# A change to a kernel

A Trainium2 kernel in raw Bass. Each change is traced through the code before it is run; then its result is given, and at the end why.

## The inputs

From the reference program:

~~~python
D_MODEL = 1024
BATCH = 1
SEQ = 512
DEPTH = 1
HEAD_DIM = 64
N_BRANCHES = 4
BRANCH_WIDTH = D_MODEL // 4
A_HEADS = BRANCH_WIDTH // HEAD_DIM
A_PATTERNS = ((128, 1), (512, 4), (2048, 16))
A_BLOCK = 128
B_HEADS = BRANCH_WIDTH // HEAD_DIM
B_LATENT = D_MODEL // 16
IDX_HEADS = 8
IDX_DIM = 32
TOPK_MAX = 256
TOPK_DIV = 4
Q_BLOCK = 128
C_HEADS = 4
C_KEY_DIM = 32
C_VAL_DIM = BRANCH_WIDTH // C_HEADS
C_GATE_RANK = 16
C_GATE_TAU = 16.0
C_CHUNK = 64
D_HEADS = 4
D_HEAD_SIZE = BRANCH_WIDTH // D_HEADS
D_DECAY_RANK = 16
D_ICLR_RANK = 16
D_GATE_RANK = 32
D_GN_EPS = 64e-5
D_IN_WIDTH = 3 * BRANCH_WIDTH + D_DECAY_RANK + D_ICLR_RANK + D_GATE_RANK
RPB_BUCKETS = 32
RPB_MAX_DIST = 2048
RPB_HEADS = A_HEADS + B_HEADS
MOE_GROUPS = 4
MOE_PER_GROUP = 8
MOE_EXPERTS = MOE_GROUPS * MOE_PER_GROUP
MOE_TOPK = 2
MOE_HIDDEN = 256
DN_ALPHA = (2 * DEPTH) ** 0.25
DN_BETA = (8 * DEPTH) ** -0.25
LN_EPS = 1e-5
IN_WIDTH = sum(w for _, w in IN_SPLITS)
DEPTH_2 = 2
GRID_W = 64
def setup_inputs(seed=0):
    out = dict(first_inputs(seed))
    for name, value in second_inputs(seed + 1).items():
        if name != "x":
            out[name + "_2"] = value
    return out
def setup_inputs(seed=0):
    import zlib
    import numpy as np
    out = dict(_drawn_inputs(seed))
    spreads = {}
    factors = {'b_kv_gain': 3.473,
     'c_norm_gain': 3.212,
     'd_w2': 3.517,
     'd_a0': 3.596,
     'd_k_k': 8.0,
     'd_k_a': 3.297,
     'd_gn_w': 4.162,
     'd_gn_b': 8.0,
     'router_g_bias': 6.278,
     'router_e_bias': 6.493,
     'norm_mem_g_2': 8.0,
     'ret_norm_g_2': 6.73,
     'pool_scale_2': 4.256,
     'na_q_norm_g_2': 8.0,
     'na_k_norm_g_2': 8.0,
     'na_rpb_2': 56.615,
     'mem_q_norm_g_2': 8.0,
     'mem_k_norm_g_2': 8.0,
     'norm_ffn_g_2': 2.965}
    for name, (base, spread) in spreads.items():
        noise = np.random.default_rng([zlib.crc32(name.encode()), seed]).standard_normal(out[name].shape)
        drawn = base * np.exp(spread * noise) if base else spread * noise
        out[name] = __import__('jax').numpy.asarray(drawn.astype(out[name].dtype))
    for name, factor in factors.items():
        out[name] = (out[name] * factor).astype(out[name].dtype)
    return out
~~~

## The kernel

This version passes the check below. Parts that the changes do not touch are left out, as marked.

~~~python
import math
from contextlib import ExitStack, contextmanager
import numpy as np
import concourse.bass as bass
from concourse import mybir
F32 = mybir.dt.float32
F32R = mybir.dt.float32r
ALU = mybir.AluOpType
ACT = mybir.ActivationFunctionType
AX = mybir.AxisListType
SEQ, D, FF, LAYERS, EXPERTS = 512, 1024, 2816, 2, 32
KT = D // 128
CHUNK = 2048
SLOTS = 2
# ... lines 15 to 17 left out
STRIP = 896
# ... lines 19 to 24 left out
ROWS = 128
OVERFLOW = 2 * SEQ // (ROWS + 1)
BLOCKS = EXPERTS + OVERFLOW
# ... lines 28 to 53 left out
        self.engine, self.sem, self.n = engine, sem, 0
# ... lines 55 to 58 left out
class Stream:
    def __init__(self, nc, ctx, dram):
        self.dram = dram
        self.raw = ctx.enter_context(nc.sbuf_tensor("w_raw", [128, SLOTS, CHUNK], F32))
# ... lines 63 to 89 left out
    def divide(self, pool):
        for c in range(self.n_split, self.to_split):
# ... lines 92 to 98 left out
            pool.tensor_tensor(self.lo[:, s, :], self.raw[:, s, :], self.hi[:, s, :].bitcast(F32),
                               ALU.subtract).then_inc(self.split, 1)
        self.n_split = self.to_split
    def round(self, act, c):
# ... lines 103 to 106 left out
        act.activation(self.hi[:, s, :], self.raw[:, s, :], ACT.Copy).then_inc(self.rounded, 1)
    def subtract(self, engine, upto=None):
        upto = self.to_split if upto is None else upto
        for c in range(self.n_split, upto):
            s = c % SLOTS
            engine.wait_ge(self.rounded, self.turn + (c + 1))
            engine.tensor_tensor(self.lo[:, s, :], self.raw[:, s, :], self.hi[:, s, :].bitcast(F32),
                                 ALU.subtract).then_inc(self.split, 1)
# ... lines 115 to 144 left out
class EarlyGates:
    def __init__(self, k, nc, ctx, first_chunk, tiles, banks, out):
        self.k, self.first, self.tiles, self.banks, self.out = k, first_chunk, tiles, banks, out
        self.loaded = [ctx.enter_context(nc.semaphore(f"gate_w_loaded{s}")) for s in range(2)]
        self.x_in = ctx.enter_context(nc.semaphore("gate_x_in"))
        self.made = ctx.enter_context(nc.semaphore("gate_made"))
        self.copied = ctx.enter_context(nc.semaphore("gate_copied"))
        self.stored = [ctx.enter_context(nc.semaphore(f"gate_stored{s}")) for s in range(2)]
        self.blocks = self.n_copied = self.n_stored = 0
    def load(self, sp, chunk):
        sp.dma_start(self.k.ws.raw[:, chunk % 2, :], self.k.ws.dram[self.first + chunk, :, :]).then_inc(
# ... lines 156 to 176 left out
    def copy(self, act, n):
        for j in range(self.n_copied, self.n_copied + n):
            act.wait_ge(self.made, j + 1)
            if j >= 2:
                act.wait_ge(self.stored[j % 2], 16 * (j // 2))
            act.activation(self.rows[:, j % 2, :], self.k.bank[self.banks[j]][:, :], ACT.Copy).then_inc(self.copied, 1)
        self.n_copied += n
    def move(self, sp, n):
        for j in range(self.n_stored, self.n_stored + n):
            sp.wait_ge(self.copied, j + 1)
            sp.dma_start(self.out[j, :, :], self.rows[:, j % 2, :]).then_inc(self.stored[j % 2], 16)
# ... lines 188 to 200 left out
def stage(k, *names, drained=False):
    nc = k.nc
    with ExitStack() as ctx:
        sems = [ctx.enter_context(nc.semaphore(n)) for n in names]
        with nc.Block(no_gpsimd_drain=not drained) as block:
            yield (block, *sems)
        for s in sems:
            nc.sync.sem_clear(s)
        nc.all_engine_barrier()
# ... lines 210 to 222 left out
def split_start(k):
    names = ("zeroed", "consts_in", "x_in", "rounded_x", "split_x")
    def scalar(act, zeroed, consts_in, x_in, rounded_x, split_x):
# ... lines 226 to 228 left out
        for t in range(KT):
            act.activation(k.xh[:, t, :], k.res[:, t, :], ACT.Copy).then_inc(rounded_x, 1)
# ... lines 231 to 241 left out
    def vector(dve, zeroed, consts_in, x_in, rounded_x, split_x):
# ... lines 243 to 249 left out
        for t in range(KT):
            dve.wait_ge(rounded_x, t + 1)
            dve.tensor_tensor(k.xl[:, t, :], k.res[:, t, :], k.xh[:, t, :].bitcast(F32), ALU.subtract).then_inc(
# ... lines 253 to 326 left out
def norm_programs(k, src, gain, bias, eps, mean, buffers, hi=None, lo=None, out=None, n=SEQ, loads=()):
# ... lines 328 to 349 left out
    def scalar(act, summed, mean_ready, centred, squared, square_used, log_ready, rstd_ready, scaled,
# ... lines 351 to 358 left out
        act.activation(rstd, k.bank[1][:, 0:n], ACT.Ln, scale=1.0 / D, bias=eps).then_inc(log_ready, 1)
# ... lines 360 to 368 left out
    def vector(dve, summed, mean_ready, centred, squared, square_used, log_ready, rstd_ready, scaled,
               rounded, tile_done, order, loads_in):
        if mean:
            dve.wait_ge(summed, 1)
            dve.tensor_scalar(mu, k.bank[0][:, 0:n], 1.0 / D, None, ALU.mult).then_inc(mean_ready, 1)
            dve.wait_ge(mean_ready, 1)
            for t in range(KT):
                dve.tensor_tensor(cent[:, t, :], src[:, t, :], mu, ALU.subtract).then_inc(centred, 1)
# ... lines 377 to 401 left out
def scale_programs(k, gain, buffer, loads=()):
# ... lines 403 to 419 left out
    def vector(dve, scaled, rounded, tile_done, loads_in):
        for i in range(KT + 1):
# ... lines 422 to 429 left out
            dve.scalar_tensor_tensor(k.xl[:, t, :], buffer[:, t % 3, :], gain(t), k.xh[:, t, :].bitcast(F32), ALU.mult,
                                     ALU.subtract).then_inc(tile_done, 1)
# ... lines 432 to 442 left out
def merge(k, scale_residual, x_dram=None, early=(), early_dram=None, eps=None):
    ws = k.ws
    late = [u for u in range(4 * KT) if u not in early]
    with memory(k, yh=("r", KT, SEQ), yl=("r", KT, SEQ), mh=("r", KT, SEQ), ml=("r", KT, SEQ), sig=(2, SEQ),
# ... lines 447 to 451 left out
        with stage(k, "gate_ready", "sigmoid_ready", "branch_ready", "banks_free", "branch_rounded", "merge_order",
# ... lines 453 to 488 left out
            def _(act):
# ... lines 490 to 496 left out
                for t in range(KT):
                    act.activation(yh[:, t, :], k.yb[:, t, :], ACT.Copy).then_inc(rounded, 1)
# ... lines 499 to 514 left out
            def _(dve):
# ... lines 516 to 518 left out
                for t in range(KT):
                    dve.wait_ge(rounded, t + 1)
                    dve.tensor_tensor(yl[:, t, :], k.yb[:, t, :], yh[:, t, :].bitcast(F32), ALU.subtract).then_inc(
                        branch_split, 1)
                for dt in range(KT):
# ... lines 524 to 535 left out
                    dve.tensor_tensor(ml[:, dt, :], part[:, 0, :], mh[:, dt, :].bitcast(F32), ALU.subtract).then_inc(
# ... lines 537 to 547 left out
def product_programs(k, tiles_in, hi, lo, scale_residual, eps, sq, banks):
    names = ("product_ready", "product_added", "squared", "square_used", "summed", "log_ready", "rstd_ready")
    ws = k.ws
    bank, sum_bank = [k.bank[b] for b in banks[0:2]], k.bank[banks[2]]
# ... lines 552 to 568 left out
    def scalar(act, product_ready, product_added, squared, square_used, summed, log_ready, rstd_ready):
# ... lines 570 to 576 left out
        act.activation(k.rstd, sum_bank[:, :], ACT.Ln, scale=1.0 / D, bias=eps).then_inc(log_ready, 1)
# ... lines 578 to 610 left out
def attention(k, units, outs, probt, strip_loads=(), gates=None, kept=None):
# ... lines 612 to 615 left out
    with memory(k, att_p=(6, SEQ), att_s=(6, 4)) as (prob, small), \
# ... lines 617 to 637 left out
        def _(pe):
            for s in range(steps + 3):
# ... lines 640 to 653 left out
                if 0 <= s - 2 < steps:
                    for v in (2 * s - 4, 2 * s - 3):
                        pe.wait_ge(probs_ready, v + 1)
                        if v >= 2:
                            pe.wait_ge(turned_copied, v - 1)
# ... lines 659 to 661 left out
                        last.then_inc(turned, 1)
                w = s - 3
                if w >= 0:
                    pe.wait_ge(turned_copied, 2 * w + 2)
# ... lines 666 to 679 left out
        def _(act):
            if kept:
                act.preload_act_table_set("natural_log_exp_and_others")
                for p in range(2):
                    act.activation(kept["work"][:, p, :], kept["rows"][p], ACT.Square).then_inc(kept_squared, 1)
            for s in range(steps + 4):
# ... lines 686 to 698 left out
                if 0 <= s - 2 < steps:
                    for v in (2 * s - 4, 2 * s - 3):
                        n = units[v]["n"]
                        act.wait_ge(turned, v + 1)
                        if s >= 4:
                            act.wait_ge(unit_done, s - 3)
                        act.activation(probt[:, v % 4, 0:n], turn_bank(v)[:, 0:n], ACT.Copy).then_inc(turned_copied, 1)
                w = s - 4
                if w >= 0 and w % 4 == 3:
                    act.wait_ge(unit_done, w + 1)
                    act.activation(outs[w // 4], out_bank(w // 4)[:, :], ACT.Copy).then_inc(out_copied, 1)
# ... lines 710 to 712 left out
        def _(dve):
            step = Order(dve, order)
            for s in range(steps + 1):
# ... lines 716 to 719 left out
                    step(dve.tensor_tensor(y, y, kept["work"][:, p, :], ALU.mult))
                    step(dve.scalar_tensor_tensor(y, y, kept["gain"](p), kept["gate"](p), ALU.mult, ALU.mult))
                if s < steps:
                    for i in (2 * s, 2 * s + 1):
# ... lines 724 to 726 left out
                        if i >= 6:
                            dve.wait_ge(turned, i - 5)
# ... lines 729 to 768 left out
def head_norm(k, jobs, gates=None):
# ... lines 770 to 812 left out
def turn(k, jobs):
    with stage(k, "turned", "turned_copied") as (block, turned, turned_copied):
        @block.tensor
        def _(pe):
            for i, (_, srcs) in enumerate(jobs):
                if i >= 2:
                    pe.wait_ge(turned_copied, i - 1)
                for j, s in enumerate(srcs):
                    last = pe.transpose(k.bank[i % 2][:, 128 * j:128 * j + 128], s, const(k, "ident"))
                last.then_inc(turned, 1)
        @block.vector
        def _(dve):
            for i, (out, srcs) in enumerate(jobs):
                dve.wait_ge(turned, i + 1)
                dve.tensor_copy(out, k.bank[i % 2][:, 0:128 * len(srcs)]).then_inc(turned_copied, 1)
# ... lines 828 to 942 left out
def mixer_c(k, pj, cv):
# ... lines 944 to 946 left out
    with memory(k, cum=(SEQ,), dec=(8,), e_tmp=(SEQ,), qd=(SEQ,), ki=(SEQ,), ku=(SEQ,), kut=(4, 128), att=(4, 4, 128),
                st=(8, 256)) as (cum, dec, tmp, qd, ki, ku, kut, att, st):
        with stage(k, "gate_ready", "abs_ready", "exp_ready", "log_ready", "cum_ready", "decays_ready",
# ... lines 950 to 973 left out
            def _(dve):
# ... lines 975 to 987 left out
                dve.tensor_tensor(chunked(tmp[:, :]), last, chunked(cum[:, :]), ALU.subtract).then_inc(cum_ready, 1)
# ... lines 989 to 996 left out
        with stage(k, "att_ready", "att_masked", "update_ready", "silu_ready", "states_ready", "out_ready",
# ... lines 998 to 1031 left out
            def _(dve):
# ... lines 1033 to 1042 left out
                mask = const(k, "gla_mask").rearrange("p (a t) -> p a t", a=1).to_broadcast([128, 4, 128])
# ... lines 1044 to 1058 left out
def mixer_d(k, pj, av, cv):
# ... lines 1060 to 1065 left out
    lg, cw, ic, ga = wk[0:2], wk[2:4], wk[4:6], wk[6:8]
    kk, bonus = rs[0:2], rs[2:4]
    at, bt = rs[4:6], rs[6:8]
# ... lines 1069 to 1073 left out
    with memory(k, tl=(SEQ,), zs=(2, 4)) as (tl, zs):
# ... lines 1075 to 1092 left out
        with stage(k, "inner_ready", "low_ready", "sigmoids_ready", "gates_copied", "vector_order") as (
                block, inner_ready, low_ready, sigmoids_ready, gates_copied, order):
            @block.scalar
            def _(act):
                act.activation(tl[0:16, :], low[0:16, :], ACT.Tanh).then_inc(inner_ready, 1)
                act.activation(tl[32:48, :], low[32:48, :], ACT.Copy).then_inc(inner_ready, 1)
                act.activation(tl[64:96, :], low[64:96, :], ACT.Sigmoid).then_inc(inner_ready, 1)
                act.wait_ge(low_ready, 6)
                for p in range(2):
                    act.activation(lg[p], k.bank[p][:, :], ACT.Sigmoid, bias=p1("w0", p)).then_inc(sigmoids_ready, 1)
# ... lines 1103 to 1131 left out
        with stage(k, "squared", "summed", "norm_ready", "exponent_ready", "exps_ready", "exps_used",
# ... lines 1133 to 1148 left out
            def _(act):
# ... lines 1150 to 1155 left out
                for p in range(2):
# ... lines 1157 to 1159 left out
                    act.activation(e_a, lg[p], ACT.Exp).then_inc(exps_ready, 1)
# ... lines 1161 to 1164 left out
            def _(dve):
# ... lines 1166 to 1174 left out
                for p in range(2):
# ... lines 1176 to 1181 left out
                    dve.tensor_tensor(c, c, mid, ALU.subtract).then_inc(exponent_ready, 1)
                    dve.wait_ge(exponent_ready, 3 * p + 2)
                    dve.tensor_tensor(lg[p], cw[p], lg[p], ALU.subtract).then_inc(exponent_ready, 1)
# ... lines 1185 to 1225 left out
def delta_chunks(k, at, bt, kt, rt, vt, btt, ktt, zs, free):
    SETS, LAG = 15, 3
    four = lambda ap: ap.rearrange("p (h t) -> p h t", h=4)
    wide = lambda name, n: const(k, name).rearrange("p (a t) -> p a t", a=1).to_broadcast([128, n, 128])
# ... lines 1230 to 1237 left out
    before = lambda c, n: SETS * (c // 2) + n
# ... lines 1239 to 1416 left out
def moe(k, gain1, bias1, gain2, bias2):
# ... lines 1418 to 1420 left out
    assert ws.n_loaded == c0 and ws.n_split == c0 and ws.blocks == 16 * c0
    ws.skipped, ws.limit = EARLY_CHUNKS + EXPERTS * MOE_CHUNKS, None
    ws.plan(0)
    ws.to_load = c0 + SLOTS
    ident, ones, up, numbers = const(k, "ident"), const(k, "ones"), const(k, "up"), const(k, "count")
    route_bias = k.mats1[:, 512:548]
# ... lines 1427 to 1450 stand in the diff
                             (nrm[:, 0:2, :], nrm[:, 0:3, :], nrm[:, 3, :], nrm[:, 4, :], nrm[:, 5:13, :]),
                             out=k.res)[1]
        flat = lambda t, a: t[:, 4 * a:4 * a + 4, :].rearrange("p a n -> p (a n)")
        g_raw = [ws.raw[:, 0, :], ws.raw[:, 1, :], raw[:, 0, :], raw[:, 1, :]]
# ... lines 1455 to 1464 stand in the diff
        small = [work[:, 5 * D + 256 * s:5 * D + 256 * s + 256] for s in range(6)]
        silu, mid, hid = small[0:2], small[2:4], small[4:6]
        first_y = [raw[:, 2, 0:D], raw[:, 2, D:2 * D], x_rows[0], x_rows[1]]
        second_y = [raw[:, 0, 0:D], raw[:, 0, D:2 * D], raw[:, 1, 0:D], raw[:, 1, D:2 * D]]
        row_hot = [work[:, 3 * D + 128 * n:3 * D + 128 * n + 128] for n in range(8)]
        block_hot = [work[:, 4 * D + BLOCKS * n:4 * D + BLOCKS * n + BLOCKS] for n in range(8)]
        squares = [work[:, D * n:D * n + D].rearrange("p (t n) -> p t n", n=128) for n in (2, 3)]
# ... lines 1472 to 1474 left out
        def _(sp):
# ... lines 1476 to 1479 left out
            def load_g(b):
                for part in range(2):
                    c = 2 * b + part
                    if c >= 4:
                        sp.wait_ge(g_split, c - 3)
                    sp.dma_start(g_raw[c % 4], weights(b, part)).then_inc(g_loaded[c % 4], 16)
            def load_d(b):
                if b >= 3:
                    sp.wait_ge(y_ready, 2 * b - 4)
                elif b:
                    sp.wait_ge(rows_turned, 8)
                sp.dma_start(d_raw[b % 3], weights(b, 2)).then_inc(d_loaded[b % 3], 16)
            sp.dma_start(router[:, :, :], k.dram["router"]).then_inc(router_in, 16)
# ... lines 1493 to 1495 left out
            for q in range(4):
                sp.wait_ge(rows_out, 2 * q + 2)
                sp.dma_start(k.rows_dram[128 * q:128 * q + 128, :], xtm[:, q, :]).then_inc(rows_stored, 16)
# ... lines 1499 to 1504 left out
            overflow = [sp.value_load(extra[0:1, b:b + 1], min_val=0, max_val=EXPERTS - 1) for b in range(OVERFLOW)]
            for b in range(EXPERTS, BLOCKS):
                load_g(b)
                load_d(b)
            sp.wait_ge(g_split, 2 * BLOCKS)
            ws.load(sp)
            for s in range(2):
                sp.wait_ge(scattered[s], 16 * ((BLOCKS + 1 - s) // 2))
# ... lines 1513 to 1521 left out
        def _(pool):
            def gather(b):
                if b < 3:
                    if b == 0:
                        pool.wait_ge(x_cleared, 1)
# ... lines 1527 to 1530 left out
                pool.indirect_dma_start(x_rows[b % 3], None, k.rows_dram,
                                        bass.IndirectOffsetOnAxis(ids[:, 0, b:b + 1], 0), bounds_check=SEQ - 1,
                                        oob_is_err=False).then_inc(gathered[b % 3], 16)
            def scatter(b):
                pool.wait_ge(y_low, b + 1)
                pool.wait_ge(y_high, b + 1)
                pool.indirect_dma_start(k.picked_dram, bass.IndirectOffsetOnAxis(ids[:, 1, b:b + 1], 0),
                                        y_rows[b % 2], None, bounds_check=2 * SEQ - 1,
                                        oob_is_err=False).then_inc(scattered[b % 2], 16)
# ... lines 1540 to 1547 left out
        def _(pe):
            norm["tensor_start"](pe, *norm_sems)
            pe.wait_ge(router_in, 16)
            for t in range(KT):
                norm["tensor"](pe, t, *norm_sems)
                for q in range(4):
                    last = pe.matmul(k.bank[4 + q][:, 0:36], k.res[:, t, tile(q)], router[:, t, :], start=t == 0,
# ... lines 1555 to 1563 left out
            for q in range(4):
                for r in range(q):
                    pe.matmul(k.bank[0][:, 32 * q:32 * q + 32], ones, mask[:, r, :], start=r == 0, stop=False)
                pe.matmul(k.bank[0][:, 32 * q:32 * q + 32], up, mask[:, q, :], start=q == 0, stop=True)
            for q in range(4):
                last = pe.matmul(k.bank[1][:, 0:32], ones, mask[:, q, :], start=q == 0, stop=q == 3)
            last.then_inc(ranks_ready, 1)
            pe.wait_ge(places_ready, 2)
            for n in range(8):
                last = pe.matmul(k.bank[4][:, 0:BLOCKS], row_hot[n], block_hot[n], start=n == 0, stop=n == 7)
            last.then_inc(slots_ready, 1)
            def gate_up(b):
                out = k.bank[b % 2][:, :]
                for t in range(KT):
                    c = 2 * b + t // 4
                    if t % 4 == 0:
                        pe.wait_ge(g_split, c + 1)
                        pe.wait_ge(x_split, c + 1)
                    hi, lo = (g[c % 4][:, 512 * (t % 4):512 * (t % 4) + 512] for g in (g_hi, g_lo))
                    xh, xl = gh[:, b % 2, tile(t)], gl[:, b % 2, tile(t)]
# ... lines 1584 to 1586 left out
                    if t == 3:
                        last.then_inc(g_used, 1)
                last.then_inc(hidden_ready, 1)
            def turn_rows(b):
                pe.wait_ge(gathered[b % 3], 16 * (b // 3 + 1))
                for half in range(2):
                    for t in range(4):
                        last = pe.transpose(k.bank[2 + half][:, tile(t)], x_rows[b % 3][:, tile(4 * half + t)], ident)
                    last.then_inc(x_turned, 1)
            def down(b):
                pe.wait_ge(turned_copied, b + 1)
                pe.wait_ge(d_loaded[b % 3], 16 * (b // 3 + 1))
# ... lines 1599 to 1606 stand in the diff
                    last.then_inc(y_ready, 1)
            def turn_hidden(b):
                pe.wait_ge(mixed, b + 1)
                for u in range(2):
                    last = pe.transpose(k.bank[6][:, tile(u)], mid[b % 2][:, tile(u)], ident)
                last.then_inc(turned, 1)
            turn_rows(0)
            for b in range(BLOCKS):
                gate_up(b)
                if b + 1 < BLOCKS:
# ... lines 1617 to 1620 left out
            down(BLOCKS - 1)
# ... lines 1622 to 1628 left out
            for q in range(4):
                pe.wait_ge(normed, q + 1)
                if q == 0:
                    pe.wait_ge(y_low, BLOCKS)
                    pe.wait_ge(y_high, BLOCKS)
                for t in range(KT):
                    last = pe.transpose(k.bank[2 * q + t // 4][:, tile(t % 4)], xtm[:, q, tile(t)], ident)
# ... lines 1636 to 1641 left out
        def _(act):
            def rounds(c):
                act.wait_ge(g_loaded[c % 4], 16 * (c // 4 + 1))
                if c >= 4:
                    if c % 2:
                        act.wait_ge(hidden_ready, (c - 4) // 2 + 1)
                    else:
                        act.wait_ge(g_used, (c - 4) // 2 + 1)
                act.activation(g_hi[c % 4], g_raw[c % 4], ACT.Copy).then_inc(g_rounded, 1)
            def rows_back(n):
                act.wait_ge(rows_turned, n + 1)
                act.activation(xtm[:, n // 2, halves[n % 2]], k.bank[2 + n % 2][:, :], ACT.Copy).then_inc(rows_out, 1)
            def round_rows(b):
                for half in range(2):
                    act.wait_ge(x_turned, 2 * b + half + 1)
# ... lines 1657 to 1662 stand in the diff
                    act.wait_ge(scattered[b % 2], 16 * (b // 2))
                act.activation(y_rows[b % 2][:, 0:SEQ], k.bank[4][:, :], ACT.Copy).then_inc(y_low, 1)
            rounds(0)
            rounds(1)
            norm["scalar"](act, *norm_sems)
            for n in range(3):
                rows_back(n)
            act.wait_ge(best_ready, 1)
            act.activation(m[:, :, 4:8], lg[:, :, 0:4], ACT.Exp).then_inc(exp_ready, 1)
# ... lines 1672 to 1676 left out
            rounds(3)
            round_rows(0)
            for b in range(BLOCKS):
                act.wait_ge(hidden_ready, b + 1)
                act.activation(silu[b % 2], k.bank[b % 2][:, 0:256], ACT.Silu).then_inc(silu_ready, 1)
                if b + 1 < BLOCKS:
# ... lines 1683 to 1691 stand in the diff
                for t in range(4):
                    last = act.activation(k.res[:, t, tile(q)], k.bank[2 * q][:, tile(t)], ACT.Identity, scale=gain2(t),
                                          bias=bias2(t))
                last.then_inc(res_ready, 1)
                act.wait_ge(res_ready, q + 1)
                act.wait_ge(res_ready2, q + 1)
# ... lines 1698 to 1701 left out
            for q in range(4):
                mean, rstd, shift = moments[:, q, 0:1], moments[:, q, 2:3], moments[:, q, 3:4]
                act.wait_ge(summed_y, q + 1)
                act.activation(rstd, moments[:, q, 1:2], ACT.Ln, bias=k.eps[:, 4:5]).then_inc(rstd_done, 1)
# ... lines 1706 to 1708 left out
                act.activation(shift, mean, ACT.Copy, scale=rstd).then_inc(rstd_done, 1)
                act.wait_ge(rstd_done, 4 * q + 3)
                act.activation(shift, shift, ACT.Copy, scale=-1.0).then_inc(rstd_done, 1)
                act.wait_ge(rstd_done, 4 * q + 4)
                act.activation(xtm[:, q, :], xtm[:, q, :], ACT.Identity, scale=rstd, bias=shift).then_inc(normed, 1)
# ... lines 1714 to 1717 left out
            act.activation(k.rstd, k.bank[0][:, :], ACT.Ln, scale=1.0 / D, bias=k.eps[:, 1:2]).then_inc(log_ready, 1)
# ... lines 1719 to 1721 left out
        def _(dve):
            norm["vector"](dve, *norm_sems)
            dve.wait_ge(norm_sems[norm_names.index("tile_done")], KT)
            dve.memset(work[:, 0:3 * D], 0.0).then_inc(x_cleared, 1)
            step = Order(dve, order)
            bc = lambda ap, n: ap.to_broadcast([128, 4, n])
            hots = [hot[:, 0, :, :], hot[:, 1, :, :]]
            dve.wait_ge(logits_ready, 1)
            for q in range(4):
                step(dve.tensor_tensor(lg[:, q, :], k.bank[4 + q][:, 0:36], route_bias, ALU.add))
            step(dve.tensor_reduce(m[:, :, 0:1], lg[:, :, 0:4], AX.X, ALU.max))
            step(dve.tensor_tensor(pick[:, :, :], lg[:, :, 0:4], bc(m[:, :, 0:1], 4), ALU.is_equal))
            dve.tensor_tensor(lg[:, :, 0:4], lg[:, :, 0:4], bc(m[:, :, 0:1], 4), ALU.subtract).then_inc(best_ready, 1)
            step(dve.tensor_tensor(pick[:, :, :], pick[:, :, :], four("rank8")[:, :, 0:4], ALU.mult))
            step(dve.tensor_reduce(m[:, :, 1:2], pick[:, :, :], AX.X, ALU.max))
            step(dve.tensor_tensor(pick[:, :, :], pick[:, :, :], bc(m[:, :, 1:2], 4), ALU.is_equal))
# ... lines 1738 to 1740 left out
            spread = pick[:, :, :].rearrange("p q (g a) -> p (q g) a", a=1).to_broadcast([128, 16, 8])
# ... lines 1742 to 1755 left out
            dve.tensor_tensor(mask[:, :, :], hots[0], hots[1], ALU.add).then_inc(mask_ready, 1)
            dve.tensor_tensor(m[:, :, 3:4], m[:, :, 1:2], m[:, :, 0:1], ALU.subtract).then_inc(best_ready, 1)
# ... lines 1758 to 1793 left out
            step(dve.tensor_tensor(ob, ob, ex, ALU.subtract))
# ... lines 1795 to 1798 left out
            dve.tensor_tensor(work[:, 3 * D:4 * D].rearrange("p (b e) -> p b e", e=128), first(128), spread8(row, 128),
                              ALU.is_equal).then_inc(places_ready, 1)
            held = work[:, 4 * D:4 * D + 8 * BLOCKS].rearrange("p (b e) -> p b e", e=BLOCKS)
            step(dve.tensor_tensor(held, first(BLOCKS), spread8(blk, BLOCKS), ALU.is_equal))
            dve.tensor_tensor(held, held, spread8(const(k, "ids"), BLOCKS), ALU.mult).then_inc(places_ready, 1)
            dve.wait_ge(slots_ready, 1)
            step(dve.tensor_scalar(slot[:, 0, :], k.bank[4][:, 0:BLOCKS], float(NOWHERE), None, ALU.add))
            step(dve.tensor_copy(ids[:, 1, :], slot[:, 0, :]))
            step(dve.tensor_scalar(slot[:, 1, :], slot[:, 0, :], float(SEQ), -float(SEQ), ALU.is_ge, ALU.mult))
            step(dve.tensor_tensor(slot[:, 1, :], slot[:, 1, :], slot[:, 0, :], ALU.add))
            dve.tensor_copy(ids[:, 0, :], slot[:, 1, :]).then_inc(ids_ready, 1)
            def split(c):
                dve.wait_ge(g_rounded, c + 1)
                dve.tensor_tensor(g_lo[c % 4], g_raw[c % 4], g_hi[c % 4].bitcast(F32), ALU.subtract).then_inc(
                    g_split, 1)
            def split_rows(b):
                for half in range(2):
                    dve.wait_ge(x_rounded, 2 * b + half + 1)
                    dve.tensor_tensor(gl[:, b % 2, halves[half]], k.bank[2 + half][:, :],
                                      gh[:, b % 2, halves[half]].bitcast(F32), ALU.subtract).then_inc(x_split, 1)
            def y_out_high(b):
                dve.wait_ge(y_ready, 2 * b + 2)
                if b >= 2:
                    dve.wait_ge(scattered[b % 2], 16 * (b // 2))
                dve.tensor_copy(y_rows[b % 2][:, SEQ:D], k.bank[5][:, :]).then_inc(y_high, 1)
# ... lines 1824 to 1827 left out
            split(3)
            for b in range(BLOCKS):
                dve.wait_ge(silu_ready, b + 1)
                dve.tensor_tensor(mid[b % 2], silu[b % 2], k.bank[b % 2][:, 256:512], ALU.mult).then_inc(mixed, 1)
                if b + 1 < BLOCKS:
                    split_rows(b + 1)
# ... lines 1834 to 1844 stand in the diff
                for t in range(4, KT):
                    last = dve.tensor_scalar(k.res[:, t, tile(q)], k.bank[2 * q + 1][:, tile(t - 4)], gain2(t), bias2(t),
                                             ALU.mult, ALU.add)
                last.then_inc(res_ready2, 1)
            for q in range(4):
                x = xtm[:, q, :]
# ... lines 1851 to 1853 left out
                for half in range(2):
                    step(dve.bn_stats(stats[:, q, 6 * half:6 * half + 6], xtm[:, q, halves[half]]))
                dve.bn_aggr(moments[:, q, 0:2], stats[:, q, :]).then_inc(summed_y, 1)
# ... lines 1857 to 1859 left out
def prepare(k, i, par, eps, pj, rv, nv, mk, mv, work, lgam, bias_dram):
# ... lines 1861 to 1867 left out
    at = 2 * SEQ + 2 * STRIP
    sq, r = k.yb[:, 0:2, :], k.yb[:, 2:4, :]
    cos, sin, turned = (k.yb[:, j, :] for j in (4, 5, 6))
# ... lines 1871 to 1876 left out
    decays = decay_strips(k, pj, work)
    with memory(k, made=(2, 512), tab=(60,), region=(4 * n_pad,), memh=("r", KT, 256),
                meml=("r", KT, 256)) as (made, tab, region, memh, meml):
        scaled = work[:, 0:3 * SEQ].rearrange("p (a n) -> p a n", n=SEQ)
# ... lines 1881 to 1884 left out
        with stage(k, "mats_in", "mem_in", "tables_in", "strips_in", "share_in", "tab_in", "sel_in0", "sel_in1",
# ... lines 1886 to 1903 left out
            def _(sp):
# ... lines 1905 to 1912 left out
                sp.dma_start(work[:, 0:2 * STRIP], tables[:, 2 * SEQ:at]).then_inc(strips_in, 16)
# ... lines 1914 to 1993 left out
            def _(act):
# ... lines 1995 to 1999 left out
                act.activation(work[:, :], region[:, 0:2048], ACT.Square).then_inc(mem_squared, 1)
                for j in range(T2_TILES):
# ... lines 2002 to 2011 left out
                    if j == 1:
                        act.wait_ge(mem_summed, 1)
                        act.activation(mem_rstd, k.bank[7][:, 0:256], ACT.Ln, scale=1.0 / D, bias=eps).then_inc(
# ... lines 2015 to 2033 left out
                    if j == 7:
                        act.dma_start(share, tables[:, at:at + 2 * SEQ].rearrange("p (a n) -> p a n", n=SEQ)).then_inc(
# ... lines 2036 to 2059 left out
                for stored in bias_stored:
                    act.wait_ge(stored, 64)
            @block.vector
            def _(dve):
# ... lines 2064 to 2069 left out
                def decay(h):
                    d = decays[h]
                    step(dve.tensor_scalar(d, work[:, STRIP:2 * STRIP], lgam[:, 2, 4 + h:5 + h], None, ALU.mult))
                    dve.scalar_tensor_tensor(d, work[:, 0:STRIP], lgam[:, 2, h:h + 1], d, ALU.mult, ALU.add).then_inc(
                        powers_ready, 1)
                def memory_low(t):
                    dve.wait_ge(mem_rounded, t + 1)
                    dve.scalar_tensor_tensor(meml[:, t, :], memt[:, t, :], par("mem", t), memh[:, t, :].bitcast(F32),
                                             ALU.mult, ALU.subtract).then_inc(mem_split, 1)
                def rotation(t):
# ... lines 2080 to 2084 left out
                    dve.tensor_tensor(turned, k.bank[4 + t % 2][:, :], sin, ALU.mult).then_inc(rotated_read, 1)
# ... lines 2086 to 2092 left out
                def pool_sums(p):
# ... lines 2094 to 2104 left out
                    dve.tensor_tensor(sums[:, p, 0:SEQ], sums[:, p, 0:SEQ], pv, ALU.subtract).then_inc(pool_ready, 1)
# ... lines 2106 to 2166 left out
def retention(k, pj, rv, decays, loads):
    with memory(k, wsc=(2, 4, SEQ)) as wsc:
        with stage(k, "scores_ready", "scores_used", "out_ready", "out_copied", "silu_done", "loads_in") as (
# ... lines 2170 to 2201 left out
            def _(dve):
                for u in range(16):
                    t, half = divmod(u, 2)
# ... lines 2205 to 2212 left out
                for p in range(2):
                    dve.wait_ge(out_ready, 4 * p + 4)
                    for half in range(2):
                        rows = slice(64 * half, 64 * half + 64)
                        dve.tensor_copy(k.yb[rows, p, :], k.bank[4 + 2 * p + half][rows, :]).then_inc(out_copied, 1)
def grid_bias_loads(bias, bias_dram):
    out = []
    for half in range(2):
# ... lines 2221 to 2255 left out
def feed_forward(k, gain, eps, next_params):
    ws = k.ws
    nf = FF // 128
    with memory(k, fh=("r", nf, SEQ), fl=("r", nf, SEQ), work=(3, SEQ)) as (fh, fl, work):
# ... lines 2260 to 2263 left out
        with stage(k, "act_ready", "lin_ready", "silu_ready", "pair_read", "halved", "vector_order", "params_in", *norm_names,
# ... lines 2265 to 2299 left out
            def _(dve):
                norm["vector"](dve, *norm_sems)
                step = Order(dve, order)
                for j in range(nf):
# ... lines 2304 to 2307 left out
                    dve.wait_ge(pair_read, j + 1)
                    step(dve.tensor_copy(fh[:, j, :], mid[:, 0, :]))
                    dve.tensor_tensor(fl[:, j, :], mid[:, 0, :], fh[:, j, :].bitcast(F32), ALU.subtract).then_inc(
                        halved, 1)
                    dve.wait_ge(halved, j + 1)
                product["vector"](dve, *product_sems)
# ... lines 2314 to 2320 stand in the diff
            sp.wait_ge(stored, 16)
            for c in (end + 1, end + 2):
                sp.wait_ge(ws.loaded[c % SLOTS], 16 * (c // SLOTS + 1))
def build(nc, dram):
    with ExitStack() as ctx:
# ... lines 2326 to 2331 stand in the diff
        k.bias_once = nc.dram_tensor("distance_bias_once", (8, 1024), F32, kind="Internal").ap()
        bias_dram = nc.dram_tensor("distance_bias", (8, 128, 1024), F32, kind="Internal").ap()
        k.rows_dram = nc.dram_tensor("token_rows", (SEQ, D), F32, kind="Internal").ap()
        k.picked_dram = nc.dram_tensor("picked_rows", (2 * SEQ, D), F32, kind="Internal").ap()
        grid_dram = nc.dram_tensor("grid_bias", (60, 4096), F32, kind="Internal").ap()
        gate_dram = nc.dram_tensor("early_gates", (len(EARLY), 128, SEQ), F32, kind="Internal").ap()
        gate_sems = ctx.enter_context(ExitStack())
        k.gates = EarlyGates(k, nc, gate_sems, PROJECT_CHUNKS, len(EARLY),
                             [7 if 7 <= j < 10 else 6 + j % 2 for j in range(len(EARLY))], gate_dram)
# ... lines 2341 to 2358 left out
        ctx.enter_context(halves_of_weights(k))
# ... lines 2360 to 2466 left out
def layer_tables():
    half = 32
# ... lines 2469 to 2493 left out
def device_arrays(v):
# ... lines 2495 to 2525 left out
    router = np.concatenate([v["router_g"][0], v["router_e"][0]], axis=1)
# ... lines 2527 to 2558 left out
~~~

## The check

Each version is built for the chip and then run in the instruction-level simulator with its race detector on. The run must end, and the outputs must be finite and agree with the reference within bounds. A version can fail by a data race, a semaphore race, a deadlock, NaN or inf, wrong values, a read of memory that it has not written, or a refusal by the build. The simulator fills memory that was never written with NaN and refuses most reads of bytes that still belong to an earlier tile. The race detector takes semaphore waits and drains, with what follows from them, as order. Queue order serves between TensorE's matmuls and transposes, except in the row-tile case below; on another engine it does not order a compute instruction's write after an earlier compute instruction's read, whatever the distance. It also counts as data races, when nothing orders them, two engines on one PSUM bank and 32-partition quadrant, reads included; two matmuls from different row tiles of one tiling mode into one bank and quadrant; and two Pool instructions in which different Q7 cores both read or both write the same 16 partitions, the cores being counted from each operand's start partition. A wait on an engine's compute instruction covers its earlier compute instructions. Most reads of SBUF or PSUM bytes last written under another tensor's name are refused, padding included.

## Change 1, to the kernel above

~~~diff
--- before.py
+++ after.py
@@ -1427,24 +1427,25 @@
     four = lambda name: const(k, name).rearrange("p (q e) -> p q e", q=4)
     norm_names = norm_programs(k, k.res, gain1, bias1, k.eps[:, 0:1], True, (None,) * 5, out=k.res)[0]
     with memory(k, raw=(3, CHUNK), work=(13 * SEQ,), gh=("r", 2, KT * ROWS), gl=("r", 2, KT * ROWS), xtm=(4, D),
-                router=(KT, 36), lg=(4, 36), pick=(4, 4), m=(4, 8), le=(4, 32), wide=(4, 32), hot=(2, 4, 32),
-                gates=(2, 4), mask=(4, 32), rank=(4, 32), per=(4, 32), cmp=(OVERFLOW, 32), at=(6, 8),
-                slot=(2, BLOCKS), stats=(4, 12), moments=(4, 4), ids=("i", 2, BLOCKS), extra=("i", 8)) as (
-            raw, work, gh, gl, xtm, router, lg, pick, m, le, wide, hot, gates, mask, rank, per, cmp, at, slot,
-            stats, moments, ids, extra), \
+                router=(KT, 36), lg=(4, 36), pick=(4, 4), m=(4, 8),
+                gates=(2, 4), cmp=(OVERFLOW, 32), at=(6, 8), slot=(2, BLOCKS), stats=(4, 12), moments=(4, 4),
+                ids=("i", 2, BLOCKS), extra=("i", 8), d_hi=("r", 2, SEQ), d_lo=("r", 2, SEQ), hid_hi=("r", 256),
+                hid_lo=("r", 256)) as (
+            raw, work, gh, gl, xtm, router, lg, pick, m, gates, cmp, at, slot, stats, moments, ids, extra, d_hi, d_lo,
+            hid_hi, hid_lo), \
             stage(k, "router_in", "logits_ready", "exp_ready", "best_ready", "rows_turned", "rows_out", "rows_stored",
                   "mask_ready", "ranks_ready", "places_ready", "slots_ready", "ids_ready", "vector_order",
                   "g_loaded0", "g_loaded1", "g_loaded2", "g_loaded3", "d_loaded0", "d_loaded1", "d_loaded2",
-                  "g_rounded", "g_split", "g_used", "x_cleared", "gathered0", "gathered1", "gathered2",
+                  "g_rounded", "g_split", "g_used", "x_cleared",
                   "x_turned", "x_rounded", "x_split", "hidden_ready", "silu_ready", "mixed", "turned",
-                  "turned_copied", "y_ready", "y_low", "y_high", "scattered0", "scattered1", "picked_in0", "picked_in1", "picked_in2", "picked_in3", "summed_y",
+                  "turned_copied", "hidden_rounded", "hidden_split", "d_rounded", "d_split", "y_ready", "y_low", "y_high", "picked_in0", "picked_in1", "picked_in2", "picked_in3", "summed_y",
                   "rstd_done", "normed", "back_turned", "res_ready", "res_ready2", "tail_square_used", "tail_log_ready", "squared_rows", "params_in", *norm_names, drained=True) as (
                 block, router_in, logits_ready, exp_ready, best_ready, rows_turned, rows_out, rows_stored,
                 mask_ready, ranks_ready, places_ready, slots_ready, ids_ready, order,
                 g_loaded0, g_loaded1, g_loaded2, g_loaded3, d_loaded0, d_loaded1, d_loaded2,
-                g_rounded, g_split, g_used, x_cleared, gathered0, gathered1, gathered2,
+                g_rounded, g_split, g_used, x_cleared,
                 x_turned, x_rounded, x_split, hidden_ready, silu_ready, mixed, turned,
-                turned_copied, y_ready, y_low, y_high, scattered0, scattered1, picked_in0, picked_in1, picked_in2, picked_in3, summed_y,
+                turned_copied, hidden_rounded, hidden_split, d_rounded, d_split, y_ready, y_low, y_high, picked_in0, picked_in1, picked_in2, picked_in3, summed_y,
                 rstd_done, normed, back_turned, res_ready, res_ready2, square_used, log_ready, squared_rows, params_in, *norm_sems):
         nrm = work[:, :].rearrange("p (a n) -> p a n", n=SEQ)
         norm = norm_programs(k, k.res, gain1, bias1, k.eps[:, 0:1], True,
@@ -1455,10 +1456,13 @@
         g_hi = [ws.hi[:, 0, :], ws.hi[:, 1, :], flat(k.xh, 0), flat(k.xh, 1)]
         g_lo = [ws.lo[:, 0, :], ws.lo[:, 1, :], flat(k.xl, 0), flat(k.xl, 1)]
         d_raw = [raw[:, 2, :], flat(k.res, 0), flat(k.res, 1)]
+        first_half = lambda b: d_raw[b % 3].rearrange("p (u n) -> p u n", u=2)[:, :, 0:SEQ]
+        table = lambda n, w=128: work[:, 5 * D + n:5 * D + n + w].rearrange("p (q e) -> p q e", e=32)
+        le, wide, mask, rank, per = (table(128 * n) for n in range(5))
+        hot = table(640, 256).rearrange("p (a q) e -> p a q e", a=2)
         g_loaded = [g_loaded0, g_loaded1, g_loaded2, g_loaded3]
         d_loaded = [d_loaded0, d_loaded1, d_loaded2]
-        gathered = [gathered0, gathered1, gathered2]
-        scattered = [scattered0, scattered1]
+        gathered, scattered = k.gathered, k.scattered
         picked_in = [picked_in0, picked_in1, picked_in2, picked_in3]
         x_rows = [work[:, D * s:D * s + D] for s in range(3)]
         y_rows = [work[:, D * s:D * s + D] for s in (3, 4)]
@@ -1599,8 +1603,16 @@
                 if b:
                     pe.wait_ge(y_low, b)
                     pe.wait_ge(y_high, b)
+                pe.wait_ge(hidden_split, b + 1)
+                pe.wait_ge(d_split, b + 1)
                 for half in range(2):
                     for u in range(2):
+                        if half == 0:
+                            hh, hl = hid_hi[:, tile(u)], hid_lo[:, tile(u)]
+                            pe.matmul(k.bank[4][:, :], hh, d_hi[:, u, :], start=u == 0, stop=False)
+                            pe.matmul(k.bank[4][:, :], hh, d_lo[:, u, :], start=False, stop=False)
+                            last = pe.matmul(k.bank[4][:, :], hl, d_hi[:, u, :], start=False, stop=u == 1)
+                            continue
                         last = pe.matmul(k.bank[4 + half][:, :], hid[b % 2][:, tile(u)],
                                          d_raw[b % 3][:, D * u + SEQ * half:D * u + SEQ * half + SEQ],
                                          start=u == 0, stop=u == 1)
@@ -1657,6 +1669,16 @@
                     if b >= 2:
                         act.wait_ge(hidden_ready, b - 1)
                     act.activation(gh[:, b % 2, halves[half]], k.bank[2 + half][:, :], ACT.Copy).then_inc(x_rounded, 1)
+            def round_down(b):
+                act.wait_ge(d_loaded[b % 3], 16 * (b // 3 + 1))
+                if b:
+                    act.wait_ge(y_ready, 2 * b - 1)
+                act.activation(d_hi[:, :, :], first_half(b), ACT.Copy).then_inc(d_rounded, 1)
+            def round_hidden(b):
+                act.wait_ge(turned, b + 1)
+                if b:
+                    act.wait_ge(y_ready, 2 * b - 1)
+                act.activation(hid_hi[:, :], k.bank[6][:, 0:256], ACT.Copy).then_inc(hidden_rounded, 1)
             def y_out_low(b):
                 act.wait_ge(y_ready, 2 * b + 1)
                 if b >= 2:
@@ -1683,9 +1705,12 @@
                     round_rows(b + 1)
                 if b + 2 < BLOCKS:
                     rounds(2 * b + 4)
+                round_hidden(b)
+                if b + 2 < BLOCKS:
                     rounds(2 * b + 5)
                 if b:
                     y_out_low(b - 1)
+                round_down(b)
             y_out_low(BLOCKS - 1)
             def rows_to_features(q):
                 act.wait_ge(back_turned, 2 * q + 1)
@@ -1834,11 +1859,19 @@
                 if b + 2 < BLOCKS:
                     split(2 * b + 4)
                 dve.wait_ge(turned, b + 1)
+                dve.wait_ge(hidden_rounded, b + 1)
+                if b:
+                    dve.wait_ge(y_ready, 2 * b - 1)
+                dve.tensor_tensor(hid_lo[:, :], k.bank[6][:, 0:256], hid_hi[:, :].bitcast(F32),
+                                  ALU.subtract).then_inc(hidden_split, 1)
                 dve.tensor_copy(hid[b % 2], k.bank[6][:, 0:256]).then_inc(turned_copied, 1)
                 if b + 2 < BLOCKS:
                     split(2 * b + 5)
                 if b:
                     y_out_high(b - 1)
+                dve.wait_ge(d_rounded, b + 1)
+                dve.tensor_tensor(d_lo[:, :, :], first_half(b), d_hi[:, :, :].bitcast(F32),
+                                  ALU.subtract).then_inc(d_split, 1)
             y_out_high(BLOCKS - 1)
             def rows_to_features(q):
                 dve.wait_ge(back_turned, 2 * q + 2)
@@ -2314,7 +2347,7 @@
 def store_out(k, c0):
     ws = k.ws
     end = c0 + LAYERS * LAYER_CHUNKS
-    with stage(k, "spare0", "spare1", "spare2", "spare3", "spare4", "spare5", "stored") as (block, _, _, _, _, _, _, stored):
+    with stage(k, "stored") as (block, stored):
         @block.sync
         def _(sp):
             sp.dma_start(k.dram["outT"], k.res[:, :, :]).then_inc(stored, 16)
@@ -2326,6 +2359,8 @@
         k = Kernel(nc, dram)
         k.bank = [ctx.enter_context(nc.psum_tensor(f"bank{b}", [128, 512], F32)) for b in range(8)]
         k.ws = Stream(nc, ctx, dram["weights"])
+        k.gathered = [ctx.enter_context(nc.semaphore(f"gathered{n}")) for n in range(3)]
+        k.scattered = [ctx.enter_context(nc.semaphore(f"scattered{n}")) for n in range(2)]
         k.xh, k.xl, k.res, k.consts, k.par1, k.par2, k.mats1, k.mats2, k.eps = ctx.enter_context(memory(
             k, xh=("r", KT, SEQ), xl=("r", KT, SEQ), res=(KT, SEQ), consts=(CONSTS,), par1=(P1_COLS,),
             par2=(P2_COLS,), mats1=(548,), mats2=(256,), eps=(5,)))
~~~

### Trace

1. The hunks in order.
 - The `memory` call loses `le, wide, hot, mask, rank, per` and gains `d_hi, d_lo` ([128,2,512] F32R) and `hid_hi, hid_lo` ([128,256] F32R).
 - The stage loses `gathered0..2` and `scattered0..1` and gains `hidden_rounded, hidden_split, d_rounded, d_split`.
 - The routing tables become views of `work` from 5*D; `first_half` views `d_raw`.
 - PE `down`: half 0 becomes three F32R products per u into bank 4.
 - ACT gains `round_down` and `round_hidden`; DVE gains the `hid_lo` and `d_lo` subtractions.
 - `store_out` drops six spare semaphores.
 - `build` makes five long-lived semaphores.

2. Names and shapes. The unpacked tuple ends `ids, extra, d_hi, d_lo, hid_hi, hid_lo`, in keyword order. The stage tuple inserts the four new names after `turned_copied` in both lists and removes the five from both, so positions match. `first_half(b)` turns 2048 columns into [2,1024] and keeps 0:512. That equals the old operand `D*u + 0 .. D*u + 512`. `d_hi[:, u, :]` is 512 wide, one bank of output. Shapes hold.

3. Do the tables overlap live parts of `work`? Here 5*D = 5120. `le..per` take 5120..5760 and `hot` takes 5760..6016; `work` ends at 6656. `row_hot` ends at 4096, and `block_hot` at 4096 + 8*39 = 4408. `x_rows` ends at 3072. The overlaps left are the norm buffer `nrm[:, 5:13]` (2560..6656) before, and `small` (5120..6656) after. Before: DVE waits `tile_done` to KT and then `logits_ready`, which follows the norm. After: `silu[0]` is written once `hidden_ready` is 1. That needs `x_split`, a DVE increment in `split_rows`, after the `ids_ready` instruction in DVE's stream. A wait on DVE covers its earlier ones, and the PE reads of `mask` precede `ranks_ready`. `hot` is split as (q=8,e=32) and then a=2, so `hot[:, 0, :, :]` is [4,32] as before. Table reads in left-out lines cannot be examined, but all printed ones close.

4. Are the new matmuls legal, and does the group accumulate? For u=0, `hh*d_hi` has start True; the next five have start False, and the last (`hl*d_hi`, u=1) has stop True. Only one group is open in bank 4. The half-1 group is in bank 5, so a `first_mm` there clears another bank. All four operands are F32R tensors, written by ACT Copy or DVE subtract with F32R output. `continue` leaves `last` set, and `last.then_inc(y_ready, 1)` still fires once per half, so `y_ready` reaches 2b+2 after `down(b)`. The sum hi*hi + hi*lo + lo*hi is the usual split product; only the lo*lo term is dropped.

5. Reads and writes of bank 6. PE `turn_hidden(b)` increments `turned` to b+1. ACT reads after that. DVE waits `hidden_rounded` b+1 before its two reads, so the two readers never share the bank at once. The next PE write waits `mixed` b+2, a DVE instruction after both DVE reads; through `hidden_rounded` that also covers ACT's read. Closed by `dve.wait_ge(hidden_rounded, b + 1)`.

6. Reuse of the single buffers. `hid_hi` and `d_hi` at block b are written after `y_ready >= 2b-1`. For b=1 that is 1: half 0 of `down(0)`, the only half reading them. For b=20 it is 39, which is half 0 of `down(19)` (38 increments before it). For b=38 it is 75, half 0 of `down(37)`. DVE's earlier reads of them precede `hidden_split` and `d_split`, both waited on by that `down`. `hid_lo` waits for 2b-1 itself, and `d_lo` comes later on the same engine behind that wait. At b=0 there is nothing earlier to protect.

7. Does a reload of `d_raw` race the new readers? `load_d(3)` waits `y_ready` 2. The second increment follows PE's wait on `d_split` 1, which follows DVE's read, which follows `d_rounded` 1, ACT's read. Both new readers are ordered. The new reads also need landed data: ACT waits `d_loaded[b%3]` at 16*(b//3+1), and DVE inherits it.

8. Could the order deadlock? Lines 1617 to 1620 are left out; the printed calls imply rows turned for b+1, `down(b-1)` and `turn_hidden(b)` in them. Block 0: ACT does silu, `round_rows(1)`, `rounds(4)`, then `round_hidden(0)` on `turned` 1. DVE does `mixed`, `split_rows(1)`, `split(4)`, then `hid_lo`. `split(4)` needs `rounds(4)`, which ACT issues before `round_hidden`; `split(5)` needs `rounds(5)`, which follows it. Then `round_down(0)` feeds `d_split` 1.
 Block 1: `down(0)` needs only block-0 results, and ACT's `y_ready` 1 comes from it.
 Block b: `down(b-1)` needs `hidden_split` b and `d_split` b, made in trip b-1, which itself waits for `y_ready` 2b-3 from `down(b-2)`. SP: `load_g(b+2)` stands behind `load_d(b+1)`, waiting `y_ready` 2b-2, from `down(b-2)` too, while ACT's `rounds(2b+4)` is in trip b.
 Last: trip 38 gives `d_split` 39, `down(38)` runs after the loop, and `y_out_low(38)` waits 77. Either order of `down(b-1)` and `turn_hidden(b)` leaves no cycle.

9. Output banks. `down(b)` waits `y_low` b and `y_high` b before writing 4 and 5, as before. ACT's `y_out_low(b-1)` still stands in trip b. Closed.

10. Long-lived semaphores. `gathered` and `scattered` are no longer cleared at the stage's end. Their counts start from zero and the routines wait for 16*(b//3+1) and 16*(b//2). `moe` builds on one set of experts, `feed_forward` serving the other layers, so a second use is not seen; the call list is left out. `stored` in `store_out` starts from a cleared id, since each `stage` clears and then runs a barrier. The moe stage holds one name fewer and the kernel four more in all at that point. The total in other stages cannot be formed.

11. Space. Freed: (5*128+256)*4 = 3584 bytes. Added: (1024+1024+256+256)*4 = 10240. Net +6656 per partition. The moe memory is then about 98160 bytes; `raw, hi, lo` of the stream and `xh, xl, res` add 98304, and mats and eps 3236, in all about 199700. Against about 208 KiB about 13,100 bytes remain for `CONSTS`, `P1_COLS` and `P2_COLS`, whose values are left out. Fit is plausible but cannot be proved.

12. Weighing. No printed access is left unordered, no wait lacks its increment, and arithmetic is preserved. The riskiest new access is ACT's overwrite of the single `d_hi` while PE may still be in `down(b-1)`; it is closed by `act.wait_ge(y_ready, 2 * b - 1)` together with half 1 reading only `hid` and `d_raw`. The remaining doubt is the unseen space total, then the left-out uses of the tables. The forecast is a pass.

Verdict before the run: it passes the check (chance of passing: 83 in 100).

### Result

The version passed the check. It also gave the right result on a Trainium2 chip.

## Why change 1 passed

A near version failed with a data race:

~~~text
PsumBankConflict: PSUM bank conflict (core 0): DVE READ(bank6) and the earlier Activation READ(bank6) both use PSUM bank 6, partitions 0-31, and nothing orders them: the earlier instruction is Activation instruction #270 and engine DVE is only synchronized with Activation instructions through #269.
Prior Instruction I-8933 : ACT Activation wait:S[turned]>=1 out=[dt.float32r@hid_hi_80_set:[[256, 128], [1, 256]]] in=[dt.float32@bank6_set:[[512, 128], [1, 256]], 0, 1, 0] func=ActivationFunctionType.Copy  update:S[hidden_rounded]++1
[cut]
~~~

From that version to this one (the hunks that bear on the fault; 4 others are left out):

~~~diff
--- before.py
+++ after.py
@@ -1861,8 +1860,10 @@
                     split(2 * b + 4)
                 dve.wait_ge(turned, b + 1)
-                dve.tensor_copy(hid[b % 2], k.bank[6][:, 0:256]).then_inc(turned_copied, 1)
                 dve.wait_ge(hidden_rounded, b + 1)
+                if b:
+                    dve.wait_ge(y_ready, 2 * b - 1)
                 dve.tensor_tensor(hid_lo[:, :], k.bank[6][:, 0:256], hid_hi[:, :].bitcast(F32),
                                   ALU.subtract).then_inc(hidden_split, 1)
+                dve.tensor_copy(hid[b % 2], k.bank[6][:, 0:256]).then_inc(turned_copied, 1)
                 if b + 2 < BLOCKS:
                     split(2 * b + 5)
~~~

The easiest place to break was PSUM bank 6, which has two readers in each trip. ACT's `round_hidden` and DVE both wait only for `turned` b+1 at first, and that leaves the two engines unordered against each other.

The line that keeps it right is `dve.wait_ge(hidden_rounded, b + 1)`, placed before both DVE reads: the `hid_lo` subtraction and `dve.tensor_copy(hid[b % 2], k.bank[6][:, 0:256])`.

In the near version that copy stood above the wait. Its message names ACT I-8933, waiting `S[turned]>=1` (so b = 0), reading bank6 and updating `hidden_rounded`, against a DVE read of bank6. DVE was synchronised only through ACT #269, not #270. The DVE instruction is cut off; it is likely that `tensor_copy`, the only DVE read of bank 6 above the wait.

The rule is in the task's check (two engines on one PSUM bank and 32-partition quadrant, reads included) and in the message. The Trainium skill's PSUM page also reports ACT and DVE reads colliding on trn2. The near version on a chip: not run.

The buffer reuse holds too. ACT overwrites `d_hi` and `hid_hi` after `y_ready` 2b-1, which is half 0 of `down(b-1)`, their only PE reader.

The trace in hindsight. The forecast was right. Step 5 decided the bank 6 risk, closing it with the same line the near run shows to be needed; step 12 ranked `d_hi` reuse as riskiest instead, which step 6 had closed. The pass settles the doubts left open in step 11 (space, with `CONSTS`, `P1_COLS` and `P2_COLS` unprinted), step 3 (table uses in left-out lines) and step 10 (semaphore total, second use of `gathered` and `scattered`). Step 8 rested on left-out lines for the places of `down(b-1)` and `turn_hidden(b)`.

To carry over. When a second engine is given a read of a PSUM bank and 32-partition quadrant that another engine already reads, check that a semaphore wait, or a drain with what follows from it, orders the two readers, and, where it is a wait, that it stands before every one of those reads on the later engine.
